# A change to a kernel

A Trainium2 kernel in Tile for eight cores. Each change is traced through the code before it is run; then its result is given, and at the end why.

## The inputs

From the reference program:

~~~python
D_MODEL = 1024
BATCH = 1
SEQ = 256
DEPTH = 2
GRID_W = 64
HEAD_DIM = 64
ROPE_THETA = 10000.0
NEG_INF = -1e30
LN_EPS = 1e-5
A_HEADS = 8
A_KV_HEADS = 2
A_WINDOW = 128
A_BLOCK = 128
B_HEADS = 8
B_KH = 8
B_KW = 16
B_QW = 16
C_HEADS = 4
C_VDIM = 2 * HEAD_DIM
C_BLOCK = 128
D_WIDTH = 512
D_BLOCKS = 8
D_CONV = 4
LRU_C = 8.0
N_BRANCH = 4
BRANCH_W = 512
PEER_HEADS = 8
PEER_KEYS = 128
PEER_N = PEER_KEYS * PEER_KEYS
PEER_QDIM = 256
PEER_TOPK = 16
PEER_CHUNK = 128
ALPHA = (2.0 * DEPTH) ** 0.25
BETA = (8.0 * DEPTH) ** -0.25
A_Q = A_HEADS * HEAD_DIM
A_KV = A_KV_HEADS * HEAD_DIM
B_QKV = B_HEADS * HEAD_DIM
C_QK = C_HEADS * 2 * HEAD_DIM
C_V = C_HEADS * C_VDIM
GATE_COLS = N_BRANCH * D_MODEL
IN_SPLITS = (A_Q, A_KV, A_KV, B_QKV, B_QKV, B_QKV, C_QK, C_QK, C_V, D_WIDTH, D_WIDTH, GATE_COLS)
IN_COLS = A_Q + 2 * A_KV + 3 * B_QKV + 2 * C_QK + C_V + 2 * D_WIDTH + GATE_COLS
kernel_name = 'hybrid_gated_encoder'
~~~

The reference program's inputs, by name, type and shape, before any split over the cores:

~~~text
x: bfloat16 [1, 256, 1024]
c: bfloat16 [1, 1024]
w_ada: bfloat16 [2, 1024, 6144]
b_ada: bfloat16 [2, 6144]
w_in: bfloat16 [2, 1024, 8960]
b_gate: bfloat16 [2, 4096]
a_sink: bfloat16 [2, 8]
b_rpb: bfloat16 [2, 8, 15, 31]
c_lambda: bfloat16 [2, 4, 64]
c_norm_g: bfloat16 [2, 512]
d_conv_w: bfloat16 [2, 4, 512]
d_conv_b: bfloat16 [2, 512]
d_wa: bfloat16 [2, 2, 8, 64, 64]
d_ba: bfloat16 [2, 2, 512]
d_wx: bfloat16 [2, 2, 8, 64, 64]
d_bx: bfloat16 [2, 2, 512]
d_lam: bfloat16 [2, 2, 512]
w_branch: bfloat16 [2, 4, 512, 1024]
w_out: bfloat16 [2, 1024, 1024]
ln_g: bfloat16 [2, 2, 1024]
ln_b: bfloat16 [2, 2, 1024]
p_wq: bfloat16 [2, 1024, 2048]
p_subkeys: bfloat16 [2, 8, 2, 128, 128]
p_u: bfloat16 [2, 16384, 1024]
p_v: bfloat16 [2, 16384, 1024]
~~~

## The kernel

This version passes the check below. Parts that the changes do not touch are left out, as marked.

~~~python
import math
import ml_dtypes
import numpy as np
import concourse.bass as bass
from concourse import mybir
from concourse.kernels.custom_comms import mesh
BF = mybir.dt.bfloat16
F32 = mybir.dt.float32
U32 = mybir.dt.uint32
A = mybir.AluOpType
AF = mybir.ActivationFunctionType
AX = mybir.AxisListType
# ... lines 13 to 16 left out
NEG = -1e30
# ... lines 18 to 38 left out
def _tables():
    bf = ml_dtypes.bfloat16
    ident = np.eye(128)
    rev = np.zeros((128, 128))
# ... lines 43 to 57 left out
    ma = np.where(np.abs(q - k) <= 128, 0.0, NEG)
    ma = np.concatenate([ma, np.zeros((256, 1))], 1).reshape(2, 128, 257).transpose(1, 0, 2)
    cq, ck = (np.arange(128) % 64)[:, None], (np.arange(256) % 64)[None, :]
    cs = np.clip(cq - 8, 0, 48)
    mb = np.where((ck >= cs) & (ck < cs + 16), 0.0, NEG)
    sw = np.arange(128) ^ 32
    sina, sinc = sina[sw], sinc[sw]
    qs = np.concatenate([cosa * 0.125, sina * 0.125, cosa, sina, cosc * 0.125, sinc * 0.125, cosc, sinc], 1)
    perm = np.zeros((128, 128))
# ... lines 67 to 69 left out
    offs, o = [], 0
# ... lines 71 to 75 left out
NC = sum(na * nb for _, na, nb in BLOCKS)
def _positions():
    keys = np.tile(np.arange(128), 2)
    pos = [(a0 + a) * 16 + b for a0, na, nb in BLOCKS for a in range(na) for b in range(nb)]
    return np.tile(np.concatenate([keys, np.tile(pos, 2)]).astype(np.int32), (128, 1))
def kernel(tc, ins, outs):
    nc = tc.nc
    V, S, P, T, SP = nc.vector, nc.scalar, nc.gpsimd, nc.tensor, nc.sync
    pid = SP.partition_id()
    pid2 = SP.snap(pid // 2)
    pid4 = SP.snap(pid // 4)
# ... lines 87 to 96 stand in the diff
        nc.allow_low_precision("bf16 operands"),
        tc.sbuf_pool(name="cst", bufs=1) as cp,
        tc.sbuf_pool(name="wts", bufs=1) as wp,
        tc.sbuf_pool(name="one", bufs=1) as op1,
        tc.sbuf_pool(name="wrk", bufs=1) as wk,
        tc.psum_pool(name="ps", bufs=6) as ps,
        tc.psum_pool(name="pt", bufs=2) as pt,
    ):
        def bank(name):
            return ps.tile([128, 512], F32, tag="b", name=name)
        def tbank(name):
            return pt.tile([128, 1024], BF, tag="t", name=name)
        ctab = cp.tile([128, tab.shape[1]], BF, name="ctab")
        SP.dma_start(out=ctab[:, 0:128], in_=tabd[:, 0:128])
        def tb(i):
            return ctab[:, offs[i][0]:offs[i][1]]
        ident, rev, iota = tb(0), tb(1), tb(3)
        e2 = tb(2).rearrange("p (h m) -> p h m", h=2)
        trig = [(tb(4)[:, i * 512:i * 512 + 256], tb(4)[:, i * 512 + 256:i * 512 + 512]) for i in range(4)]
        mb, perm = tb(6), tb(7)
        ma = tb(5).rearrange("p (h k) -> p h k", h=2)
        o_trig, o_mask = offs[4][0], offs[5][0]
        def columns(out, raw, n):
            tp = tbank("col")
            T.transpose(tp[:, 0:n], raw, ident[0:n, 0:n])
            return V.tensor_copy(out, tp[:, 0:n])
        craw = cp.tile([20, 128], BF, name="craw")
        SP.dma_start(out=craw[0:8, :], in_=ins["c"][0].rearrange("(k p) -> k p", p=128))
        SP.dma_start(out=craw[8:20, :], in_=ins["b_ada"].rearrange("l c -> (l c)").rearrange("(x p) -> x p", p=128))
# ... lines 126 to 133 left out
        vraw = cp.tile([90, 128], BF, name="vraw")
        vT = cp.tile([128, 90], BF, name="vT")
        for j, nm in enumerate(("d_ba", "d_bx", "d_lam")):
# ... lines 137 to 140 left out
        P.dma_start(out=vraw[16:18, :], in_=ins["c_norm_g"][:, :])
        for j, nm in enumerate(("ln_g", "ln_b")):
            P.dma_start(out=vraw[18 + j * 32:50 + j * 32, :], in_=ins[nm].rearrange("l q d -> (l q d)").rearrange("(x p) -> x p", p=128))
        SP.dma_start(out=vraw[82:90, :], in_=ins["b_gate"].rearrange("l c -> (l c)").rearrange("(x c) -> x c", c=1024)[:, bass.ds(pid * 128, 128)])
        lnT = vT[:, 18:82].rearrange("p (j l q k) -> p j l q k", j=2, l=2, q=2)
        def load_ada(l):
            ada = wp.tile([128, 8, 768], BF, tag="ada", name=f"ada{l}")
            src = ins["w_ada"][l].rearrange("(k p) c -> p k c", p=128)
            dm = [SP.dma_start(out=ada[:, :, q * 256:q * 256 + 256], in_=src[:, :, q * 256:q * 256 + 256]) for q in range(3)]
            return ada, dm
        def load_win(l, part, t=None):
            src = ins["w_in"][l].rearrange("(k p) c -> p k c", p=128)
            dm = []
            def ld(o, i):
                dm.append(SP.dma_start(out=o, in_=i))
            if part == 0:
                w = wp.tile([128, 8, 1280], BF, tag="win", name=f"win{l}")
                dd = wp.tile([128, 8, 256], BF, tag="dd", name=f"dd{l}")
                t = (w, dd)
            w, dd = t[:2]
# ... lines 161 to 173 left out
            if part == 3:
                for n in range(4):
                    ld(w[:, :, 768 + n * 128:896 + n * 128], src[:, :, bass.ds(pid * 128 + 4864 + n * 1024, 128)])
            return t, dm
        cn05 = cp.tile([128, 1], F32, name="cn05")
        P.memset(cn05[:], -0.5)
        ones = cp.tile([128, 128], BF, name="ones")
        P.memset(ones[:], 1.0)
        iox = cp.tile([128, 128, 8], BF, name="iox")
        P.iota(iox[:], pattern=[[1, 128], [0, 8]], base=0, channel_multiplier=0, allow_small_or_imprecise_dtypes=True)
        iok = cp.tile([128, 16, 16], BF, name="iok")
        P.iota(iok[:], pattern=[[1, 16], [0, 16]], base=0, channel_multiplier=0, allow_small_or_imprecise_dtypes=True)
        SYNC = mybir.DependencyInfo(mybir.DependencyClass.Sync, mybir.DependencyReason.DATA)
# ... lines 187 to 192 stand in the diff
                gate(dmas[:1], after)
            for d in dmas:
                if len(chained) >= depth:
                    gate([d], chained[-depth])
                chained.append(d)
        def cload(nm, shp, src, out=None, dt=BF):
            t = cp.tile(shp, dt, name=nm)
            return t, SP.dma_start(out=t[:] if out is None else out(t), in_=src)
        def smalls_load():
            d, dm = {}, []
            def ld(nm, shp, src, out=None, dt=BF):
                t, i = cload(nm, shp, src, out, dt)
# ... lines 205 to 211 stand in the diff
            ld("rpb", [7, 2, 31], ins["b_rpb"][:, 0, 4:11, :].rearrange("l r c -> r l c"))
            return d, dm
        def smalls_late():
            d, dm = {}, []
            t, i = cload("sk", [128, 4, 128], ins["p_subkeys"].rearrange("l o q k d -> k (l o q) d"))
            d["sk"] = t
            dm.append(i)
            return d, dm
        def small(l, sr):
            d = {}
            f = lambda nm, shp, dt=BF: cp.tile(shp, dt, name=f"{nm}{l}")
            d["bg"] = f("bg", [128, 4], F32)
            P.tensor_scalar(d["bg"][:], vT[:, 82 + 4 * l:86 + 4 * l], 0.5, 0.0, A.mult, A.add)
            d["cv"] = f("cv", [128, 5], F32)
            P.tensor_copy(d["cv"][:, 0:4], vT[:, 6 + 4 * l:10 + 4 * l])
            P.tensor_copy(d["cv"][:, 4:5], vT[:, 14 + l:15 + l])
            d["bab"] = f("bab", [128, 2], F32)
            P.tensor_scalar(d["bab"][:].unsqueeze(2), vT[:, 0:4].rearrange("p (j l) -> p j l", l=2)[:, :, l:l + 1], 0.5, 0.0, A.mult, A.add)
# ... lines 230 to 234 left out
            P.tensor_scalar(d["cg"][:], vT[:, 16 + l:17 + l], 1.0 - lam_init, 0.0, A.mult, A.add)
            d["ma"] = f("mal", [128, 2, 257])
            P.tensor_copy(d["ma"][:], ma)
            for h in range(2):
                P.tensor_copy(d["ma"][:, h, 256:257], sr["snk"][:, l:l + 1])
# ... lines 240 to 245 left out
            for q in range(2):
                src = bass.AP(base.tensor, base.offset, [[1, 64], [128, 7], [1, 64]])
                SP.dma_start(out=d["bt"][q * 64:q * 64 + 64, q:q + 7, :], in_=src)
            return d
        def small_shared():
            lamt = cp.tile([128, 2, 4, 64], BF, name="lam")
            P.dma_start(out=lamt[:].rearrange("p l a b -> p (l a b)"), in_=ins["c_lambda"].rearrange("l a b -> (l a b)").partition_broadcast(128))
            e = cp.tile([128, 3, 2], F32, name="spe")
            lam = vT[:, 4:6]
            V.tensor_scalar(e[:, 2, :], lam, -1.0, 0.0, A.mult, A.max)
# ... lines 256 to 262 stand in the diff
            S.activation(ls[:], ls[:], AF.Exp)
            S.activation(e[:, 1, :], e[:, 0, :], AF.Ln, bias=1.0)
            V.tensor_add(e[:, 2, :], e[:, 2, :], e[:, 1, :])
            d = {}
            d["nsp"] = cp.tile([128, 2], F32, name="nsp")
            V.tensor_scalar(d["nsp"][:], e[:, 2, :], -4.0, None, A.mult)
            d["nlam"] = cp.tile([128, 2], F32, name="nlam")
            lv = ls[:].rearrange("p (l a) -> p l a", a=2)
            V.tensor_tensor(d["nlam"][:], lv[:, :, 1], lv[:, :, 0], A.subtract)
            for l in range(2):
                li = 0.8 - 0.6 * math.exp(-0.3 * l)
                V.tensor_scalar(d["nlam"][:, l:l + 1], d["nlam"][:, l:l + 1], -li, None, A.add)
            return d
        def small_late(l, sl, d):
            d["lnT"] = [[lnT[:, j, l, q, :] for q in range(2)] for j in range(2)]
            skT = cp.tile([128, 2, 128], BF, name=f"skT{l}")
            for q in range(2):
                tp = tbank("skt")
# ... lines 281 to 283 left out
        def load_mid(l):
            wb = ins["w_branch"][l]
            dm = []
            ab = wp.tile([128, 8, 128], BF, tag="wab", name=f"wab{l}")
# ... lines 288 to 294 left out
            wo = wp.tile([128, 1024], BF, tag="wo", name=f"wo{l}")
            dm.append(SP.dma_start(out=wo[:], in_=ins["w_out"][l]))
            wq = wp.tile([128, 8, 256], BF, tag="wq", name=f"wq{l}")
            dm.append(SP.dma_start(out=wq[:], in_=ins["p_wq"][l].rearrange("(k p) c -> p k c", p=128)))
            return dict(ab=ab, wc=wc, wd=wd, wo=wo, wq=wq), dm
        def load_rows(l, nm, n, bufs):
            ts, dm = [], []
            for c in range(16):
                t = wp.tile([128, 1024], BF, tag=n, bufs=bufs, name=f"{n}{l}_{c}")
                dm.append(SP.dma_start(out=t[:], in_=ins[nm][l, c * 128:(c + 1) * 128, :]))
                ts.append(t)
            return ts, dm
        def make_mod(l, ada):
            m = bank("modps")
# ... lines 309 to 316 stand in the diff
            mm = cp.tile([128, 6, 8], F32, name=f"mm{l}")
            V.tensor_copy(mm[:].rearrange("p j b -> p (j b)").rearrange("p (r c) -> p r c", c=6), mo[:, :, 0:6])
            return mm, i
        def gate_rows(l, mm, j, scale, nm, after=None):
            out = wp.tile([128, 1024], BF, tag="gr" + nm, name=f"gr{nm}{l}")
            dg = wk.tile([128, 8, 128], BF, tag="pbs", bufs=2, name="dg")
            gs = wk.tile([128, 8], BF, tag="gs", name="gs")
            g0 = V.tensor_scalar(gs[:], mm[:, j, :], scale, None, A.mult)
            if after is not None:
                gate([g0], after)
            V.tensor_tensor(dg[:], ident.unsqueeze(1).to_broadcast([128, 8, 128]), gs[:].unsqueeze(2).to_broadcast([128, 8, 128]), A.mult)
            for n in range(2):
                g = bank("grp")
                T.matmul(g[:], ones[:], dg[:, 4 * n:4 * n + 4, :].rearrange("p b e -> p (b e)"), start=True, stop=True)
                S.copy(out[:, n * 512:(n + 1) * 512], g[:])
            return out
# ... lines 333 to 341 left out
        def moments(pp):
# ... lines 343 to 345 left out
            mv = wk.tile([32, 4], F32, tag="mv", name="mv")
# ... lines 347 to 350 left out
        def layer_norm(pp):
            mv = moments(pp)
# ... lines 353 to 358 left out
        def to_cols(xn, g, b, stationary):
            tp = tbank("xtp")
# ... lines 361 to 363 left out
            own = wk.tile([128, 8, 32], F32, tag="gel", name="own")
# ... lines 365 to 369 left out
            rv = rcv[:].rearrange("p r (k h a) -> p k h r a", k=8, h=2)
            hT = None
            if stationary:
                hT = wk.tile([128, 8, 256], BF, tag="hT", name="hT")
# ... lines 374 to 391 left out
        def sum_rows(rcs, xa):
            res = []
            for n in range(2):
                o = bank("xs")
                T.matmul(o[0:32, :], ident[0:32, 0:32], xa[:, n * 512:(n + 1) * 512], start=True, stop=False)
                for h in range(2):
                    last = T.matmul(o[0:32, :], e2[:, h, :], rcs[h][:, n * 512:(n + 1) * 512], start=False, stop=(h == 1))
                res.append(o[0:32, :])
            return res, last
        def keep_warm(src, n):
            b = bank("warm")
            for _ in range(n):
                T.matmul(b[:], src[:, 0:128], src[:, 0:512], start=True, stop=True)
        def proj(out, w, cols, mv, n=128):
            for k in range(8):
# ... lines 407 to 448 stand in the diff
                    T.transpose(tp[:, c * 128:(c + 1) * 128], pn[:, c * 128:(c + 1) * 128], ident)
# ... lines 450 to 554 stand in the diff
            sdd = wk.tile([128, 256], BF, tag="sdd", name="sdd")
# ... lines 556 to 562 stand in the diff
            mx = wk.tile([128, 4, 256], F32, tag="mx", name="mx")
            mt = wk.tile([128, 256], BF, tag="sab", name="mt")
            for n in (2, 0, 1, 3):
                pb = bank("pb")
                o = pb[:, 0:256]
                if n < 2:
                    for r in range(8):
                        T.matmul(o, mid["ab"][n * 64:n * 64 + 64, r, :], rab[n * 64:n * 64 + 64, r, :], start=(r == 0), stop=(r == 7))
                elif n == 2:
                    for h in range(4):
                        T.matmul(o, mid["wc"][:, h, :], rc[:, 2 * h:2 * h + 2, :].rearrange("p a b -> p (a b)"), start=(h == 0), stop=(h == 3))
                else:
                    for r in range(8):
                        last = T.matmul(o, mid["wd"][:, r, :], rd[:, r, :], start=(r == 0), stop=(r == 7))
                V.scalar_tensor_tensor(mx[:, n, :], gt[:, n, :], 1.0, o, A.add, A.mult)
                if n == 0 or n == 1:
                    V.tensor_tensor(mx[:, 2, :], mx[:, 2, :], mx[:, n, :], A.add)
            V.tensor_tensor(mt[:], mx[:, 3, :], mx[:, 2, :], A.add)
            pbs = wk.tile([128, 2, 1024], BF, tag="hT", name="pbb")
            for h in range(2):
                for n in range(2):
                    b = bank("wo")
                    T.matmul(b[:], mt[:, h * 128:(h + 1) * 128], mid["wo"][:, n * 512:(n + 1) * 512], start=True, stop=True)
                    (V.tensor_copy if n == 0 else S.copy)(pbs[:, h, n * 512:(n + 1) * 512], b[:])
            rcb = wk.tile([128, 2, 1024], BF, tag="rcv", name="rcb")
            mesh.tile_mesh_alltoall_device(tc, rcb[:], pbs[:], "R (S a) h c -> S (R a) h c", replica_groups=G)
            rcs = [rcb[:, h, :] for h in range(2)]
            return rcs, last
# ... lines 591 to 594 left out
        def turn(un, c, big=None, both=False):
            tp = tbank("utp")
            for k in range(8):
                T.transpose(tp[:, k * 128:(k + 1) * 128], un[c][:, k * 128:(k + 1) * 128], ident)
            uT = wp.tile([128, 1024], BF, tag="uT", bufs=5, name="uT") if big is None else big[:, c, :]
            for n in range(2):
                (V.tensor_copy if both and n else S.copy)(uT[:, n * 512:(n + 1) * 512], tp[:, n * 512:(n + 1) * 512])
            return uT
        def peer(l, mv, mid, sd, un, pre):
# ... lines 604 to 612 left out
            for q in range(2):
                b = bank("q")
                proj(b[:, 0:256], mid["wq"], q * 128, mv)
                S.copy(qT[:, q, :], b[:, 0:256])
            s = wk.tile([128, 2, 2, 128], F32, tag="gt", name="s")
            v16 = wk.tile([128, 2, 2, 16], F32, tag="v16", bufs=1, name="v16")
            for h in range(2):
                b = bank("sk")
                for q in range(2):
                    marks["scored"] = T.matmul(b[:, q * 128:(q + 1) * 128], qT[:, q, h * 128:(h + 1) * 128], sd["skT"][:, q, :], start=True, stop=True)
                V.scalar_tensor_tensor(s[:, h, :, :].rearrange("p q k -> p (q k)").bitcast(U32), b[:, 0:256].bitcast(U32), 0xFFFFFF80, kpos[:, 0:256], A.bitwise_and, A.bitwise_or)
            for h in range(2):
# ... lines 625 to 631 stand in the diff
            for a0, na, nb in BLOCKS:
                V.tensor_tensor(cand[:, :, o:o + na * nb].rearrange("p h (a b) -> p h a b", b=nb),
                                v16[:, :, 0, a0:a0 + na].unsqueeze(3).to_broadcast([128, 2, na, nb]),
                                v16[:, :, 1, 0:nb].unsqueeze(2).to_broadcast([128, 2, na, nb]), A.add)
# ... lines 636 to 638 left out
            i16 = wk.tile([128, 64], U32, tag="i16", bufs=1, name="i16")
            V.tensor_single_scalar(i16[:], v16[:].rearrange("p h q k -> p (h q k)").bitcast(U32), 127, A.bitwise_and)
            i16f = wk.tile([128, 2, 2, 16], BF, tag="i16f", bufs=1, name="i16f")
            P.tensor_copy(i16f[:].rearrange("p h q k -> p (h q k)"), i16[:])
# ... lines 643 to 647 left out
            sm = wk.tile([128, 2, 2], F32, tag="gsm", bufs=1, name="gsm")
# ... lines 649 to 658 left out
            eqs = wk.tile([128, 2, 2, 16, 16], BF, tag="th", name="eqs")
            for q in range(2):
# ... lines 661 to 665 left out
                if q == 0:
                    V.reciprocal(ge[:, 2], ge[:, 2])
                    V.scalar_tensor_tensor(ge[:, 0], ge[:, 1], 1.0, ge[:, 2], A.add, A.mult)
                    V.reduce_sum(sm[:, 0, :], ge[:, 0], axis=AX.X)
                    V.reciprocal(sm[:, 1, :], sm[:, 0, :])
                    V.tensor_tensor(pk[:, 2], ge[:, 0], sm[:, 1, :].unsqueeze(2).to_broadcast([128, 2, 16]), A.mult)
            tp = tbank("pkt")
            tv = tp[0:16, 0:768].rearrange("p (b t) -> p b t", b=6)
            for v_ in range(3):
                for h in range(2):
                    T.transpose(tv[:, v_ * 2 + h, :], pk[:, v_, h, :], ident)
            pkT = wk.tile([16, 6, 128], BF, tag="th", name="pkT")
# ... lines 678 to 684 stand in the diff
            obs = wk.tile([128, 2, 128, 8], BF, tag="mx", name="obs")
            for h in range(2):
                ws = op1.tile([128, 128, 16], BF, tag="ws", name="ws")
                for cth in range(2):
                    ab_ = slice(cth * 8, cth * 8 + 8)
                    def bc(v_):
                        return pr[:, v_ * 2 + h, ab_].unsqueeze(1).to_broadcast([128, 128, 8])
# ... lines 692 to 695 left out
                    for g in range(2):
                        b = bank("w")
                        for t in range(4):
                            T.matmul(b[:, t * 128:(t + 1) * 128], ob[:, :, g * 4 + t], oa[:, :, g * 4 + t], start=True, stop=True)
                        o = cth * 8 + g * 4
                        marks["ws%d" % h] = S.copy(ws[:, :, o:o + 4].rearrange("p i t -> p t i"), b[:].rearrange("p (t i) -> p t i", t=4))
# ... lines 702 to 708 stand in the diff
            rcs, aw = [], []
            for h in range(2):
                aw.append(wk.tile([128, 16, 128], BF, tag=("rcv", "mx")[h], name="aw"))
                wv = wrs[h][:].rearrange("p r (i a) -> p i r a", a=16)
                for c4 in range(4):
                    cs = slice(c4 * 4, c4 * 4 + 4)
                    av = ag[:, cs, h * 128:(h + 1) * 128].rearrange("p c (r a) -> p c r a", a=16)
                    V.tensor_tensor(aw[h][:, cs, :].rearrange("p c (r a) -> p c r a", a=16), av, wv[:, cs], A.mult)
            def vmm(b, h, c, n):
                T.matmul(b[:], aw[h][:, c, :], vw[c][:, n * 512:(n + 1) * 512], start=(c == 0), stop=(c == 15))
            for h in range(2):
                yb = [bank("y%d" % i) for i in range(2)]
                if h == 0:
                    for c in range(16):
                        vmm(yb[0], h, c, 0)
                        vmm(yb[1], h, c, 1)
                else:
                    for n in range(2):
                        for c in range(16):
                            vmm(yb[n], h, c, n)
                ys = wk.tile([128, 1024], BF, tag="pbs", bufs=2, name="ys")
                for n in range(2):
# ... lines 731 to 748 stand in the diff
        hT = wk.tile([128, 8, 256], BF, tag="hT", name="hT0")
        for k in range(8):
# ... lines 751 to 772 stand in the diff
        d1 += dm_[:-1]
        gate(d1, made)
        chained += d1
        xown = wk.tile([32, 1024], BF, tag="xn", name="xown")
        d6 = []
        for h in range(2):
            d6.append(SP.dma_start(out=xown[h * 16:(h + 1) * 16, :], in_=ins["x"][0][bass.ds(pid * 16 + h * 128, 16), :]))
        sl, dl = smalls_late()
        d6 += dl + dm_[-1:]
        d6.append(SP.dma_start(out=kpos[:], in_=kposd[:, :]))
        rows0, dr = ln_rows(0, 0, ALPHA)
        chain(d6 + dr)
        xa = wk.tile([32, 1024], BF, tag="xa", bufs=2, name="xa0")
# ... lines 786 to 792 stand in the diff
                ada1, da = load_ada(1)
                chain(da + du[4:])
            else:
# ... lines 796 to 806 stand in the diff
            pre += [turn(un, c, big, True) for c in range(6, 8)]
            pp, summed = sum_rows(rcs, xa)
            g2 = gate_rows(l, mods[l], 5, 1.0, "2")
# ... lines 810 to 816 stand in the diff
                vw, dv_ = load_rows(l, "p_v", "v", 16)
                chain(dv_)
            rows1, dr = ln_rows(l, 1, ALPHA)
            if l == 0:
                small_d[1] = small(1, sr)
                small_late(1, sl, small_d[1])
                ag1, ab1 = affine_cols(1, "n", mods[1], 1, 0, small_d[0]["lnT"][0][1], small_d[0]["lnT"][1][1])
                for q in range(4):
                    if q == 0:
                        win, dq = load_win(1, 0)
                        dr += dq
                    else:
                        dr += load_win(1, q, win)[1]
# ... lines 830 to 836 stand in the diff
                chain(du[0:8] + dv_)
                g1 = gate_rows(1, mods[1], 2, 0.5, "1")
            if l == 0:
                keep_warm(rcs[0], 12)
            pp, summed = sum_rows(rcs, xa)
            if l == 0:
                gate(win[2], summed)
# ... lines 844 to 850 stand in the diff
                t = wk.tile([32, 1024], F32, tag="mx", name="fo")
                fo = wk.tile([32, 1024], BF, tag="xa", bufs=2, name="fob")
                for n in range(2):
                    hs = slice(n * 512, n * 512 + 512)
                    V.scalar_tensor_tensor(t[:, hs], pp[n], ms[:, 0:1], rows1[:, 0, hs], A.subtract, A.mult)
                for n in range(2):
                    hs = slice(n * 512, n * 512 + 512)
                    V.scalar_tensor_tensor(fo[:, hs], t[:, hs], ms[:, 3:4], rows1[:, 1, hs], A.mult, A.add)
                fr = wk.tile([128, 2, 1024], BF, tag="hT", name="fr")
                mesh.tile_mesh_allgather_device(tc, fr[:], fo[:], "R (h a) d -> S (R a) h d", sizes={"h": 2}, replica_groups=G)
                SP.dma_start(out=outs[0][0].rearrange("(h p) d -> p h d", p=128), in_=fr[:])
~~~

## The check

Each version is built for the chip and then run in the instruction-level simulator with its race detector on. The run must end, and the outputs must be finite and agree with the reference within bounds. A version can fail by a data race, a semaphore race, a deadlock, NaN or inf, wrong values, a read of memory that it has not written, or a refusal by the build. The simulator fills memory that was never written with NaN and refuses most reads of bytes that still belong to an earlier tile. Tile gives a tile its slot at its first write; tiles of one tag take their slots in the order in which the code first writes them, while other ready work may be reordered; a deadlock over slots is found when the kernel is built. The race detector takes semaphore waits and drains, with what follows from them, as order. Queue order serves between TensorE's matmuls and transposes, except in the row-tile case below; on another engine it does not order a compute instruction's write after an earlier compute instruction's read, whatever the distance. It also counts as data races, when nothing orders them, two engines on one PSUM bank and 32-partition quadrant, reads included; two matmuls from different row tiles of one tiling mode into one bank and quadrant; and two Pool instructions in which different Q7 cores both read or both write the same 16 partitions, the cores being counted from each operand's start partition. A wait on an engine's compute instruction covers its earlier compute instructions. Most reads of SBUF or PSUM bytes last written under another tensor's name are refused, padding included.

## Change 1, to the kernel above

~~~diff
--- before.py
+++ after.py
@@ -87,10 +87,11 @@
     tab, offs = _tables()
     tabd = nc.inline_tensor(tab, name="ktab")
     kposd = nc.inline_tensor(_positions().astype(np.uint32), name="kpos_tab")
-    par_np = np.zeros((8, 128, 2), np.float32)
+    o_qc = offs[4][0] + 1024
+    sel = np.zeros((8, 128, 2, 2, 128), tab.dtype)
     for r in range(8):
-        par_np[r, :, r % 2] = 1.0
-    pard = nc.inline_tensor(par_np, name="kpar")
+        sel[r, :, :, r % 2, :] = tab[:, o_qc:o_qc + 512].reshape(128, 2, 2, 128)[:, :, r % 2, :]
+    seld = nc.inline_tensor(sel.reshape(8, 128, 512), name="ksel")
     scr = nc.dram_tensor("rpb_scr", [2, 7, 128], BF)
     with (
         nc.allow_non_contiguous_dma(reason="small vectors"),
@@ -187,6 +188,10 @@
         def gate(dmas, after):
             for d in dmas:
                 tc.add_manual_dep(d.ins, after.ins.name, SYNC, reason="dma window")
+        mls = []
+        for l in range(2):
+            mls.append(cp.tile([128, 8], F32, name=f"ml{l}"))
+            P.memset(mls[l][:], 0.0)
         chained = []
         def chain(dmas, after=None, depth=3):
             if after is not None:
@@ -205,7 +210,6 @@
                 d[nm] = t
                 dm.append(i)
                 return t
-            ld("par", [128, 2], pard[bass.ds(pid, 1)].rearrange("o p c -> p (o c)"), dt=F32)
             for j, nm in enumerate(("d_wa", "d_wx")):
                 ld("w" + nm, [64, 2, 2, 64], ins[nm].rearrange("l d o i j -> i (l d o) j"), out=lambda t: t[:].rearrange("i l d j -> i (l d) j"))
             ld("snk", [128, 2], ins["a_sink"].rearrange("l o -> (l o)").partition_broadcast(128))
@@ -256,7 +260,7 @@
             V.scalar_tensor_tensor(e[:, 0, :], e[:, 2, :], -2.0, lam, A.mult, A.subtract)
             S.activation(e[:, 0, :], e[:, 0, :], AF.Exp)
             tv = lamt[:].rearrange("p l (a b) c -> p (l a) b c", b=2)
-            pr = wk.tile([128, 4, 64], F32, tag="gel", name="lpr")
+            pr = wk.tile([128, 4, 64], F32, tag="pnc", name="lpr")
             ls = cp.tile([128, 4], F32, name="lsm")
             V.tensor_tensor(pr[:], tv[:, :, 0, :], tv[:, :, 1, :], A.mult)
             V.reduce_sum(ls[:], pr[:], axis=AX.X)
@@ -309,8 +313,7 @@
             for c in range(6):
                 for k in range(8):
                     T.matmul(m[:, c:c + 1], ada[:, k, c * 128:(c + 1) * 128], cact[:, k:k + 1], start=(k == 0), stop=(k == 7))
-            ml = cp.tile([128, 8], F32, name=f"ml{l}")
-            P.memset(ml[:], 0.0)
+            ml = mls[l]
             i = V.tensor_tensor(ml[:, 0:6], m[:, 0:6], bada[:, l, :], A.add)
             mo = cp.tile([128, 8, 8], F32, name=f"mod{l}")
             mesh.tile_mesh_allgather_device(tc, mo[:], ml[:], "R p f -> S p R f", replica_groups=G)
@@ -407,42 +410,25 @@
                 T.matmul(out, w[:, k, cols:cols + n], mv(k), start=(k == 0), stop=(k == 7))
         def attention(l, mv, hT, win, sd, late, wo):
             w, dd = win[:2]
-            def rope(c0, ti, nm, halves=False):
+            def rope_in(c0):
                 b = bank("rp")
-                bv = b[:].rearrange("p (a t) -> p a t", a=2)
-                proj(bv[:, 0, :], w, c0, mv)
+                proj(b[:, 0:256], w, c0, mv)
+                return b
+            def rope_trig(b, ti):
                 t1 = wk.tile([128, 256], BF, tag="t1", bufs=3, name="t1")
                 t2 = wk.tile([128, 256], BF, tag="t2", bufs=3, name="t2")
-                V.tensor_tensor(t1[:], bv[:, 0, :], trig[ti][0], A.mult)
-                V.tensor_tensor(t2[:], bv[:, 0, :], trig[ti][1], A.mult)
-                n = 128 if halves else 256
-                ops = [(m, t[:, o:o + n]) for o in range(0, 256, n) for m, t in ((ident, t1), (perm, t2))]
-                for k, (m, t) in enumerate(ops):
-                    T.matmul(bv[:, 1, 0:n], m, t, start=(k == 0), stop=(k == len(ops) - 1))
+                V.tensor_tensor(t1[:], b[:, 0:256], trig[ti][0], A.mult)
+                V.tensor_tensor(t2[:], b[:, 0:256], trig[ti][1], A.mult)
+                return t1, t2
+            def rope_out(b, t, nm, n=256):
+                ops = [(m, x[:, o:o + n]) for o in range(0, 256, n) for m, x in ((ident, t[0]), (perm, t[1]))]
+                for k, (m, x) in enumerate(ops):
+                    T.matmul(b[:, 256:256 + n], m, x, start=(k == 0), stop=(k == len(ops) - 1))
                 o = wk.tile([128, n], BF, tag="o" + nm, name="o" + nm)
-                S.copy(o[:], bv[:, 1, 0:n])
+                S.copy(o[:], b[:, 256:256 + n])
                 return o
-            db = bank("dp")
-            dv = db[:].rearrange("p (a t) -> p a t", a=2)
-            proj(dv[:, 0, :], dd, 0, mv)
-            proj(dv[:, 1, :], dd, 128, mv)
-            xd = wk.tile([128, 259], F32, tag="xd", name="xd")
-            P.memset(xd[:, 0:2], 0.0)
-            P.memset(xd[:, 258:259], 0.0)
-            begun = V.tensor_copy(xd[:, 2:258], dv[:, 0, :])
-            qs = rope(256, 2, "qs", True)
-            kc = rope(384, 3, "kc")
-            gel = wk.tile([128, 256], F32, tag="gel", name="gel")
-            S.activation(gel[:], dv[:, 1, :], AF.Gelu_apprx_tanh)
-            cv = sd["cv"]
-            ex = []
-            def softmax(sps, n, nm, bufs):
-                m = wk.tile([128, 4], F32, tag="sm" + nm, bufs=bufs, name="sm")
-                V.tensor_reduce(m[:, 0:1], sps, AX.X, A.max, negate=True)
-                p = wk.tile([128, 257], BF, tag="pr" + nm, bufs=bufs, name="pr")
-                ex.append(S.activation(p[:, 0:n], sps, AF.Exp, bias=m[:, 0:1], accum_out=m[:, 2:3]))
-                V.reciprocal(m[:, 3:4], m[:, 2:3])
-                return p, m
+            def exps(p, m, k, sps, n):
+                S.activation(p[:, 0:n], sps, AF.Exp, bias=m[:, k:k + 1], accum_out=m[:, k + 2:k + 3])
             def transp(pn):
                 tp = tbank("ptp")
                 for c in range(2):
@@ -450,105 +436,155 @@
                 o = wk.tile([128, 256], BF, tag="pT", bufs=3, name="pT")
                 V.tensor_copy(o[:], tp[:, 0:256])
                 return o
-            def scores(h, br):
-                sb = bank("sc")
+            def weigh(pT, h, br):
                 lo = br * 64
-                if br == 0:
-                    n = 257
-                    T.matmul(sb[:, 0:257], ident, sd["ma"][:, h, :], start=True, stop=False)
-                else:
-                    n = 256
-                    T.matmul(sb[:, 0:256], ident, mb, start=True, stop=False)
-                    T.matmul(sb[:, 0:256], rev, sd["bt"][:].rearrange("p a b -> p (a b)")[:, (3 - 2 * h) * 64:(3 - 2 * h) * 64 + 256], start=False, stop=False)
-                T.matmul(sb[:, 0:256], qab[lo:lo + 64, h * 128:(h + 1) * 128], kab[lo:lo + 64, :], start=False, stop=True)
-                p, m = softmax(sb[:, 0:n], n, "a", 4)
-                pn = wk.tile([128, 256], BF, tag="pn", bufs=4, name="pn")
-                V.tensor_scalar(pn[:], p[:, 0:256], m[:, 3:4], None, A.mult)
-                return pn
-            def weigh(oab, h, br, pn):
-                lo = br * 64
-                pT = transp(pn)
                 for c in range(2):
                     T.matmul(oab[lo:lo + 64, h * 128:(h + 1) * 128], vt[:, c, lo:lo + 64], pT[:, c * 128:(c + 1) * 128], start=(c == 0), stop=(c == 1))
             gt = wk.tile([128, 4, 256], BF, tag="gt", name="gt")
-            def out_gate(n):
-                gb = bank("gt")
-                proj(gb[:, 0:256], w, 768 + n * 128, mv)
-                S.activation(gt[:, n, :], gb[:, 0:256], AF.Tanh, scale=0.5, bias=sd["bg"][:, n:n + 1])
-            pr = []
-            for mm_ in range(2):
-                sb = bank("sc")
-                T.matmul(sb[:, 0:256], qs[mm_ * 64:mm_ * 64 + 64, :], kc[mm_ * 64:mm_ * 64 + 64, :], start=True, stop=True)
-                pr.append(softmax(sb[:, 0:256], 256, "c%d" % mm_, 1))
+            gbs = {}
+            def gate_in(n):
+                if n % 2 == 0:
+                    gbs[n // 2] = bank("gt")
+                proj(gbs[n // 2][:, (n % 2) * 256:(n % 2) * 256 + 256], w, 768 + n * 128, mv)
+            def gate_out(n):
+                S.activation(gt[:, n, :], gbs[n // 2][:, (n % 2) * 256:(n % 2) * 256 + 256], AF.Tanh, scale=0.5, bias=sd["bg"][:, n:n + 1])
+            cv = sd["cv"]
             xc = wk.tile([128, 256], F32, tag="xc", name="xc")
-            V.tensor_scalar(xc[:], xd[:, 0:256], cv[:, 0:1], cv[:, 4:5], A.mult, A.add)
-            for j in range(1, 4):
-                V.scalar_tensor_tensor(xc[:], xd[:, j:j + 256], cv[:, j:j + 1], xc[:], A.mult, A.add)
+            def conv(j):
+                if j == 0:
+                    V.tensor_scalar(xc[:], xd[:, 0:256], cv[:, 0:1], cv[:, 4:5], A.mult, A.add)
+                else:
+                    V.scalar_tensor_tensor(xc[:], xd[:, j:j + 256], cv[:, j:j + 1], xc[:], A.mult, A.add)
+            rm = wk.tile([128, 3], F32, tag="rm", name="rm")
+            S.activation(rm[0:1, 0:1], cn05[0:1, :], AF.Exp)
+            xd = wk.tile([128, 259], F32, tag="xd", name="xd")
+            P.memset(xd[:, 0:2], 0.0)
+            P.memset(xd[:, 258:259], 0.0)
+            bq, bk = rope_in(256), rope_in(384)
+            tq = rope_trig(bq, 2)
+            qs = rope_out(bq, tq, "qs", 128)
+            db = bank("dp")
+            proj(db[:, 0:256], dd, 0, mv)
+            tk = rope_trig(bk, 3)
+            kc = rope_out(bk, tk, "kc")
+            begun = V.tensor_copy(xd[:, 2:258], db[:, 0:256])
+            bqa = rope_in(0)
+            sb = bank("sc")
+            for i in range(2):
+                T.matmul(sb[:, i * 256:i * 256 + 256], qs[i * 64:i * 64 + 64, :], kc[i * 64:i * 64 + 64, :], start=True, stop=True)
+            conv(0)
+            conv(1)
+            mc = wk.tile([128, 6], F32, tag="mc", name="mc")
+            pc = wk.tile([128, 2, 256], BF, tag="pc", name="pc")
+            V.tensor_reduce(mc[:, 0:2], sb[:].rearrange("p (a k) -> p a k", a=2), AX.X, A.max, negate=True)
+            for i in range(2):
+                exps(pc[:, i, :], mc, i, sb[:, i * 256:i * 256 + 256], 256)
+            bka = rope_in(128)
+            tqa = rope_trig(bqa, 0)
+            qab = rope_out(bqa, tqa, "qab")
+            tka = rope_trig(bka, 1)
+            vb = bank("vp")
+            vt = wk.tile([128, 2, 256], BF, tag="vt", name="vt")
+            for h in range(2):
+                for k in range(8):
+                    T.matmul(vb[:, h * 256:(h + 1) * 256], hT[:, k, h * 128:(h + 1) * 128], w[:, k, 512:768], start=(k == 0), stop=(k == 7))
+                if h == 0:
+                    kab = rope_out(bka, tka, "kab")
+            S.copy(vt[:].rearrange("p h c -> p (h c)"), vb[:])
+            conv(2)
+            conv(3)
             xcb = wk.tile([64, 256], BF, tag="xcb", name="xcb")
             V.tensor_copy(xcb[:], xc[0:64, :])
-            vt = wk.tile([128, 2, 256], BF, tag="vt", name="vt")
-            vb = bank("vp")
-            for h in range(2):
-                for k in range(8):
-                    T.matmul(vb[:, h * 256:(h + 1) * 256], hT[:, k, h * 128:(h + 1) * 128], w[:, k, 512:768], start=(k == 0), stop=(k == 7))
-            S.copy(vt[:].rearrange("p h c -> p (h c)"), vb[:])
-            qab = rope(0, 0, "qab")
-            kab = rope(128, 1, "kab")
-            V.tensor_scalar(pr[1][1][:, 3:4], pr[1][1][:, 3:4], sd["nlam"], None, A.mult)
+            V.reciprocal(mc[:, 4:6], mc[:, 2:4])
+            V.tensor_scalar(mc[:, 5:6], mc[:, 5:6], sd["nlam"], None, A.mult)
             pn = wk.tile([128, 256], F32, tag="pnc", name="pnc")
-            V.tensor_scalar(pn[:], pr[0][0][:, 0:256], pr[0][1][:, 3:4], None, A.mult)
+            V.tensor_scalar(pn[:], pc[:, 0, :], mc[:, 4:5], None, A.mult)
             pd = wk.tile([128, 256], BF, tag="pdc", name="pdc")
-            V.scalar_tensor_tensor(pd[:], pr[1][0][:, 0:256], pr[1][1][:, 3:4], pn[:], A.mult, A.add)
+            V.scalar_tensor_tensor(pd[:], pc[:, 1, :], mc[:, 5:6], pn[:], A.mult, A.add)
+            sa = [None, None]
+            btf = sd["bt"][:].rearrange("p a b -> p (a b)")
+            def score_a(h):
+                sa[h] = bank("sca")
+                T.matmul(sa[h][:, 0:257], ident, sd["ma"][:, h, :], start=True, stop=False)
+                T.matmul(sa[h][:, 0:256], qab[0:64, h * 128:(h + 1) * 128], kab[0:64, :], start=False, stop=True)
+            score_a(0)
+            sbb = bank("scb")
+            for h in range(2):
+                o = sbb[:, h * 256:h * 256 + 256]
+                T.matmul(o, ident, mb, start=True, stop=False)
+                T.matmul(o, rev, btf[:, (3 - 2 * h) * 64:(3 - 2 * h) * 64 + 256], start=False, stop=False)
+                T.matmul(o, qab[64:128, h * 128:(h + 1) * 128], kab[64:128, :], start=False, stop=True)
+            score_a(1)
+            rb = bank("lru")
+            rv = rb[:].rearrange("p (a t) -> p a t", a=2)
+            for j in range(2):
+                T.matmul(rv[:, j, :], sd["wab"][j], xcb[:], start=True, stop=True)
             pT = transp(pd)
+            gate_in(0)
+            th = wk.tile([128, 2, 256], F32, tag="th", name="th")
+            tl = wk.tile([128, 256], F32, tag="tl", name="tl")
+            aa = wk.tile([128, 256], F32, tag="aa", name="aa")
+            S.activation(th[:, 0, :], rv[:, 0, :], AF.Tanh, scale=0.5, bias=sd["bab"][:, 0:1])
+            S.activation(aa[:], th[:, 0, :], AF.Exp, scale=sd["nsp"], bias=sd["nsp"])
+            S.activation(tl[:], th[:, 0, :], AF.Tanh, scale=sd["nsp"], bias=sd["nsp"])
+            z = wk.tile([128, 256], F32, tag="z2", name="z2")
+            P.tensor_tensor(z[:], aa[:], aa[:], A.mult)
+            m4 = wk.tile([128, 2, 6], F32, tag="m4", name="m4")
+            pa = wk.tile([128, 4, 257], BF, tag="pra", name="pra")
+            pn4 = wk.tile([128, 4, 256], BF, tag="pn", name="pn")
+            V.tensor_reduce(m4[:, 0, 0:1], sa[0][:, 0:257], AX.X, A.max, negate=True)
+            exps(pa[:, 0, :], m4[:, 0], 0, sa[0][:, 0:257], 257)
+            V.tensor_reduce(m4[:, 1, 0:2], sbb[:].rearrange("p (a k) -> p a k", a=2), AX.X, A.max, negate=True)
+            for h in range(2):
+                exps(pa[:, 2 + h, :], m4[:, 1], h, sbb[:, h * 256:h * 256 + 256], 256)
+            V.tensor_reduce(m4[:, 0, 1:2], sa[1][:, 0:257], AX.X, A.max, negate=True)
+            exps(pa[:, 1, :], m4[:, 0], 1, sa[1][:, 0:257], 257)
             oc = bank("oc")
             for c in range(2):
                 T.matmul(oc[:, 0:128], pT[:, c * 128:(c + 1) * 128], vt[:, c, 128:256], start=(c == 0), stop=(c == 1))
+            gate_in(1)
             jk = wk.tile([128, 128], F32, tag="jk", name="jk")
-            rm = wk.tile([128, 3], F32, tag="rm", name="rm")
             S.activation(jk[:], oc[:, 0:128], AF.Square, accum_out=rm[:, 0:1])
+            V.scalar_tensor_tensor(z[:], z[:], 1.0, tl[:], A.add, A.mult)
+            S.activation(th[:, 1, :], rv[:, 1, :], AF.Tanh, scale=0.5, bias=sd["bab"][:, 1:2])
+            sq = wk.tile([128, 256], F32, tag="sq", name="sq")
+            S.activation(sq[:], z[:], AF.Sqrt, scale=-0.25)
             V.tensor_scalar(rm[:, 1:2], rm[:, 0:1], 1.0 / 128, EPS, A.mult, A.add)
             P.tensor_tensor(rm[:, 2:3], rm[:, 1:2], cn05[:], A.pow)
-            on = wk.tile([128, 128], BF, tag="on", name="on")
-            V.tensor_scalar(on[:], oc[:, 0:128], rm[:, 2:3], None, A.mult)
-            rb = bank("lru")
-            rv = rb[:].rearrange("p (a t) -> p a t", a=2)
-            th = wk.tile([128, 2, 256], F32, tag="th", name="th")
-            for j in range(2):
-                T.matmul(rv[:, j, :], sd["wab"][j], xcb[:], start=True, stop=True)
-                S.activation(th[:, j, :], rv[:, j, :], AF.Tanh, scale=0.5, bias=sd["bab"][:, j:j + 1])
-            tl = wk.tile([128, 256], F32, tag="tl", name="tl")
-            S.activation(tl[:], th[:, 0, :], AF.Tanh, scale=sd["nsp"], bias=sd["nsp"])
-            out_gate(2)
-            p00, p01 = scores(0, 0), scores(0, 1)
-            tp = tbank("octp")
-            T.transpose(tp[:, 0:128], on[:], ident)
-            sc = wk.tile([128, 128], BF, tag="scs", name="scs")
-            V.tensor_scalar(sc[:], tp[:, 0:128], sd["cg"][:], None, A.mult)
+            for h, k in ((0, 0), (1, 0), (1, 1), (0, 1)):
+                V.reciprocal(m4[:, h, 4 + k:5 + k], m4[:, h, 2 + k:3 + k])
+                V.tensor_scalar(pn4[:, 2 * h + k, :], pa[:, 2 * h + k, 0:256], m4[:, h, 4 + k:5 + k], None, A.mult)
+                if (h, k) == (0, 0):
+                    on = wk.tile([128, 128], BF, tag="on", name="on")
+                    V.tensor_scalar(on[:], oc[:, 0:128], rm[:, 2:3], None, A.mult)
+                if (h, k) == (1, 0):
+                    tp = tbank("octp")
+                    T.transpose(tp[:, 0:128], on[:], ident)
+                    pA = transp(pn4[:, 0, :])
+                    sc = wk.tile([128, 128], BF, tag="scs", name="scs")
+                    V.tensor_scalar(sc[:], tp[:, 0:128], sd["cg"][:], None, A.mult)
             rc = wk.tile([128, 8, 128], BF, tag="xr", bufs=2, name="rc")
             mesh.tile_mesh_allgather_device(tc, rc[:], sc[:], "R p f -> S p R f", replica_groups=G)
-            p10, p11 = scores(1, 0), scores(1, 1)
-            aa = wk.tile([128, 256], F32, tag="aa", name="aa")
-            S.activation(aa[:], th[:, 0, :], AF.Exp, scale=sd["nsp"], bias=sd["nsp"])
-            z = wk.tile([128, 256], F32, tag="z2", name="z2")
-            P.tensor_tensor(z[:], aa[:], aa[:], A.mult)
-            V.scalar_tensor_tensor(z[:], z[:], 1.0, tl[:], A.add, A.mult)
+            oab = bank("oab")
+            weigh(pA, 0, 0)
             ix = wk.tile([128, 256], F32, tag="ix", name="ix")
             V.scalar_tensor_tensor(ix[:], th[:, 1, :], 1.0, xc[:], A.add, A.mult)
-            sq = wk.tile([128, 256], F32, tag="sq", name="sq")
-            gate([S.activation(sq[:], z[:], AF.Sqrt, scale=-0.25)], ex[-1])
-            S.activation(rm[0:1, 1:2], sq[0:1, 0:1], AF.Gelu_apprx_tanh)
             P.tensor_tensor(ix[:], sq[:], ix[:], A.mult)
-            oab = bank("oab")
-            weigh(oab, 0, 0, p00)
-            weigh(oab, 0, 1, p01)
-            out_gate(0)
-            weigh(oab, 1, 0, p10)
-            weigh(oab, 1, 1, p11)
+            gate_in(2)
+            pB = transp(pn4[:, 2, :])
+            weigh(pB, 0, 1)
+            pB = transp(pn4[:, 3, :])
+            pA = transp(pn4[:, 1, :])
+            weigh(pB, 1, 1)
+            weigh(pA, 1, 0)
+            gb = bank("dg")
+            proj(gb[:, 0:256], dd, 128, mv)
+            gel = wk.tile([128, 256], F32, tag="gel", name="gel")
+            S.activation(gel[:], gb[:, 0:256], AF.Gelu_apprx_tanh)
             sab = wk.tile([128, 256], BF, tag="sab", name="sab")
             V.tensor_copy(sab[:], oab[:, 0:256])
             rab = op1.tile([128, 8, 256], BF, tag="ws", name="rab")
             mesh.tile_mesh_allgather_device(tc, rab[:], sab[:], "R p f -> S p R f", replica_groups=G)
-            out_gate(1)
             hh = wk.tile([128, 256], F32, tag="z2", name="hh")
             V.tensor_tensor_scan(hh[0:64, :], aa[0:64, :], ix[0:64, :], 0.0, A.mult, A.add)
             V.tensor_tensor_scan(hh[64:128, ::-1], aa[64:128, ::-1], ix[64:128, ::-1], 0.0, A.mult, A.add)
@@ -556,7 +592,9 @@
             ended = V.tensor_tensor(sdd[:], hh[:], gel[:], A.mult)
             rd = op1.tile([128, 8, 256], BF, tag="wr", name="rd", bufs=2)
             mesh.tile_mesh_allgather_device(tc, rd[:], sdd[:], "R p f -> S p R f", replica_groups=G)
-            out_gate(3)
+            gate_in(3)
+            for n in (2, 0, 1, 3):
+                gate_out(n)
             V.tensor_tensor(wo[:], wo[:], late()[:], A.mult)
             return rab, rc, rd, gt, begun, ended
         def mix_out(l, rab, rc, rd, gt, mid):
@@ -625,7 +663,7 @@
                 for q in range(2):
                     tmp = wk.tile([128, 128], F32, tag="tk", name="tk")
                     top16(s[:, h, q, :], v16[:, h, q, :], tmp[:])
-            for c in range(9):
+            for c in range(10):
                 hidden(c)
             cand = wk.tile([128, 2, NC], F32, tag="cand", bufs=1, name="cand")
             o = 0
@@ -678,7 +716,7 @@
             marks["picked"] = V.tensor_copy(pkT[:], tv)
             pr = wk.tile([128, 6, 16], BF, tag="pr", bufs=1, name="pr")
             mesh.tile_mesh_alltoall_device(tc, pr[:], pkT[:], "R k b (S a) -> S (R k) b a", replica_groups=G)
-            for c in range(9, 11):
+            for c in range(10, 12):
                 hidden(c)
             wrs = []
             oas = wk.tile([128, 2, 128, 8], BF, tag="hT", name="oas")
@@ -702,7 +740,7 @@
                 wr = op1.tile([128, 8, 256], BF, tag="wr", bufs=2, name="wr")
                 mesh.tile_mesh_alltoall_device(tc, wr[:], ws[:].rearrange("p (s i) t -> p s (i t)", s=8), "R p S f -> S p R f", replica_groups=G)
                 wrs.append(wr)
-                for c in ((11, 12, 13), (14, 15))[h]:
+                for c in ((12, 13), (14, 15))[h]:
                     hidden(c)
             return wrs, ag, marks
         def experts(wrs, ag, vw, g2r):
@@ -731,18 +769,18 @@
                     V.tensor_tensor(ys[:, n * 512:(n + 1) * 512], yb[n][:], g2r[:, n * 512:(n + 1) * 512], A.mult)
                 rcs.append(exchange_half(ys))
             return rcs
-        ada0, _ = load_ada(0)
         x0 = op1.tile([128, 2, 1024], BF, tag="ws", name="x0")
         SP.dma_start(out=x0[:], in_=ins["x"][0].rearrange("(h p) d -> p h d", p=128))
+        ada0, _ = load_ada(0)
         win, _ = load_win(0, 0)
         kpos = cp.tile([128, 256 + 2 * NC], U32, name="kpos")
-        mm0, made = make_mod(0, ada0)
         xT = op1.tile([128, 8, 256], BF, tag="wr", bufs=2, name="xT")
         for h in range(2):
             tp = tbank("x0t")
             for k in range(8):
                 T.transpose(tp[:, k * 128:(k + 1) * 128], x0[:, h, k * 128:(k + 1) * 128], ident)
             (V.tensor_copy if h else S.copy)(xT[:, :, h * 128:(h + 1) * 128], tp[:].rearrange("p (k t) -> p k t", k=8))
+        mm0, made = make_mod(0, ada0)
         mods = [mm0]
         s10 = cp.tile([128, 8], F32, name="s10")
         V.tensor_scalar(s10[:], mm0[:, 1, :], 1.0, None, A.add)
@@ -751,22 +789,20 @@
             if k in (2, 5):
                 S.activation(hT[:, k, :], xT[:, k, :], AF.Identity, scale=s10[:, k:k + 1], bias=mm0[:, 0, k:k + 1])
             else:
-                V.tensor_scalar(hT[:, k, :], xT[:, k, :], s10[:, k:k + 1], mm0[:, 0, k:k + 1], A.mult, A.add)
+                ready = V.tensor_scalar(hT[:, k, :], xT[:, k, :], s10[:, k:k + 1], mm0[:, 0, k:k + 1], A.mult, A.add)
         mv = lambda k, hT=hT: hT[:, k, :]
-        gate([columns(vT[:], vraw[:], 90)], made)
+        gate([columns(vT[:], vraw[:], 90)], ready)
         sr = small_shared()
         _, d1 = load_win(0, 1, win)
-        d1.append(SP.dma_start(out=ctab[:, o_trig:o_mask], in_=tabd[:, o_trig:o_mask]))
+        d1.insert(1, SP.dma_start(out=ctab[:, o_qc:o_qc + 512], in_=seld[bass.ds(pid, 1)].rearrange("o p c -> p (o c)")))
+        d1.insert(3, SP.dma_start(out=ctab[:, o_qc + 512:o_mask], in_=tabd[:, o_qc + 512:o_mask]))
+        d1.append(SP.dma_start(out=ctab[:, o_trig:o_qc], in_=tabd[:, o_trig:o_qc]))
         d1.append(SP.dma_start(out=ctab[:, o_mask:], in_=tabd[:, o_mask:]))
         sv, dv_ = smalls_load()
         sr.update(sv)
-        par = sr["par"]
         d1 += dv_
         d1.append(SP.dma_start(out=ctab[:, 128:o_trig], in_=tabd[:, 128:o_trig]))
         d1 += load_win(0, 2, win)[1]
-        for i in range(2):
-            for h in range(2):
-                V.tensor_scalar(trig[2][i][:, h * 128:(h + 1) * 128], trig[2][i][:, h * 128:(h + 1) * 128], par[:, h:h + 1], None, A.mult)
         small_d = [small(0, sr), None]
         d1 += load_win(0, 3, win)[1]
         mid, dm_ = load_mid(0)
@@ -786,7 +822,8 @@
         V.tensor_scalar(xa[:], xown[:], ALPHA, None, A.mult)
         for l in range(2):
             sd = small_d[l]
-            *br, begun, ended = attention(l, mv, hT, win, sd, (lambda: gate_rows(0, mods[0], 2, 0.5, "1")) if l == 0 else (lambda: g1), mid["wo"])
+            with tc.manual_schedule(engines={mybir.EngineType.PE, mybir.EngineType.Activation, mybir.EngineType.DVE}):
+                *br, begun, ended = attention(l, mv, hT, win, sd, (lambda: gate_rows(0, mods[0], 2, 0.5, "1", ready)) if l == 0 else (lambda: g1), mid["wo"])
             if l == 0:
                 un, du = load_rows(l, "p_u", "un", 8)
                 chain(du[0:4])
@@ -796,11 +833,15 @@
                 chain(du[8:])
                 rows0, dr = ln_rows(l, 0, ALPHA)
                 chain(dr)
-            rcs, mixed = mix_out(l, *br, mid)
+            big = wp.tile([128, 10, 1024], BF, tag="win", name="big")
+            n0 = 0 if l == 0 else 4
+            order = tc.manual_schedule(engines={mybir.EngineType.PE, mybir.EngineType.Activation, mybir.EngineType.DVE})
+            with order:
+                pre = [turn(un, c, big, True) for c in range(n0)]
+                rcs, mixed = mix_out(l, *br, mid)
             if l == 0:
                 small_late(0, sl, small_d[0])
-            big = wp.tile([128, 10, 1024], BF, tag="win", name="big")
-            pre = [turn(un, c, big, True) for c in range(6)]
+            pre += [turn(un, c, big, True) for c in range(n0, 6)]
             if l == 0:
                 mm1, _ = make_mod(1, ada1)
                 mods.append(mm1)
@@ -810,7 +851,7 @@
             xn = layer_norm(pp)
             ag, ab = affine_cols(l, "p", mods[l], 4, 3, sd["lnT"][0][0], sd["lnT"][1][0])
             mvp, _, sent = to_cols(xn, ag, ab, False)
-            pre += [turn(un, c, big) for c in range(8, 10)]
+            pre += [turn(un, c, big) for c in range(8, 10)] + [turn(un, c) for c in range(10, 12)]
             xa = residual(xn, rows0, sent)
             wrs, act, marks = peer(l, mvp, mid, sd, un, pre)
             if l == 0:
@@ -830,7 +871,8 @@
                 mid, dm_ = load_mid(1)
                 dr += dm_
             chain(dr)
-            rcs = experts(wrs, act, vw, g2)
+            with tc.manual_schedule(engines={mybir.EngineType.PE, mybir.EngineType.DVE}):
+                rcs = experts(wrs, act, vw, g2)
             if l == 0:
                 un, du = load_rows(1, "p_u", "un", 8)
                 vw, dv_ = load_rows(1, "p_v", "v", 16)
@@ -844,7 +886,7 @@
                 keep_warm(rcs[0], 6)
                 xn = layer_norm(pp)
                 mv, hT, sent = to_cols(xn, ag1, ab1, True)
-                keep_warm(rcs[1], 14)
+                keep_warm(rcs[1], 24)
                 xa = residual(xn, rows1, sent)
             else:
                 ms = moments(pp)
~~~

### Trace

1. Hunks in order.
 - `kpar` becomes `ksel`, a [8,128,512] inline table; `o_qc = offs[4][0] + 1024`.
 - `mls`, two [128,8] F32 tiles zeroed early by Pool; `make_mod` uses them.
 - The `par` load is dropped; `lpr` moves from tag `gel` to `pnc`.
 - `attention` is rewritten: split rope, banks `rp`, `dp`, `sc`, `vp`, `sca`, `scb`, `lru`, `gt`, `oc`, `oab`, `dg`, and tiles `mc`, `pc`, `m4`, `pra`, `pn`, `rm`.
 - `hidden` ranges become 0-9, 10-11, 12-13, 14-15.
 - Preamble: `x0` load first, `make_mod` later, trig loads split, `ready` as gate.
 - `manual_schedule` around `attention`, early `turn`s plus `mix_out`, and `experts`; two more `uT` turns; `keep_warm` 24.

2. `ksel`. The slice `tab[:, o_qc:o_qc + 512]` is two tables (cos, sin) of 256 columns. `reshape(128, 2, 2, 128)[:, :, r % 2, :]` has shape (128,2,128), as does the target `sel[r, :, :, r % 2, :]`. The other half stays zero. Formerly a 0/1 `par` multiplied the same halves of `trig[2]`. For r=3, half 1 is kept both ways. The loads cover `o_trig:o_qc`, `o_qc:o_qc+512`, `o_qc+512:o_mask` and `o_mask:`; with `0:128` and `128:o_trig` there is no gap. Closed.

3. `mls`. `P.memset(mls[l][:], 0.0)` precedes the write of columns 0:6 and the allgather of all 8; columns 6:8 are therefore written. `cp` has one slot per name. Closed.

4. `lpr` under `pnc`: [128,4,64] F32 is 1024 bytes, as is `pn` [128,256] F32. Its last reader is the `reduce_sum` in `small_shared`, long before `pn` is written. Closed.

5. Rope banks. Could VectorE read `b[:, 0:256]` while TensorE writes `b[:, 256:512]`? `rope_out` multiplies `t[0]` and `t[1]`, which both reads of the bank produce, so the matmuls come after them. For `qs`, n=128 gives four matmuls into 256:384, start only on k=0. All are K=128. `S.copy` follows. Closed.

6. Slots of tag `b`, six of them, with PE, ACT and DVE held in order. First writes: bq, bk, db, bqa, sb, bka fill six. vb needs bq, freed by the `qs` copy. sca0 and scb can take bk (after `kc`) and db (after `begun`), sca1 can take sb (after both `exps`), lru bqa (after `qab`), gt bka (after `kab`), oc vb (after the `vt` copy). All those readers stand earlier in code order. `oab` takes sca0, freed by the first `exps`. The second gt and `dg` take further freed banks. No cycle in the printed order.

7. Slots of tag `t`, two of them: `octp` and the `ptp` of `pA` are live together; `pA` is copied, then `sc` reads `octp`. The next `transp` comes after both. `pT` has three: pA, then pB, pB, pA; the first pA is read by `weigh(pA, 0, 0)` before the fourth write needs a slot. Closed.

8. The bank `sb`:
 `for i in range(2): T.matmul(sb[:, i * 256:i * 256 + 256], qs[i * 64:i * 64 + 64, :], kc[i * 64:i * 64 + 64, :], start=True, stop=True)`.
 Trip i=0: operands at SBUF partitions 0-63, K=64, so row tile 0; output is partitions 0-127, columns 0-255. Trip i=1: operands at partitions 64-127, K=64, so row tile 64; output is partitions 0-127, columns 256-511. `bank` is [128,512] F32, exactly 2 KiB, so both outputs are one bank, and both cover all four quadrants.
 Before the change `sb = bank("sc")` stood inside the loop over `mm_`, giving each row tile its own bank. Now it stands outside.

9. Does anything order the two? Disjoint columns do not help: the PSUM page of the Trainium skill says different row tiles may not access one bank at the same time, and records that two TensorE writes from different row tiles of one tiling mode into one bank and quadrant raise the collision error. The two are adjacent on TensorE in the code. Both read `qs` and `kc`, whose last writes are the earlier `S.copy` calls, so trip 1 waits for nothing newer than trip 0 does. No reader stands between them: `V.tensor_reduce(mc[:, 0:2], ...)` follows both. `manual_schedule` fixes issue order only; queue order between TensorE instructions does not serve across row tiles of one tiling mode in one bank and quadrant, and Tile adds no semaphore between these two TensorE writes to one tile. The suspicion holds, in both layers and on every core.

10. Same test on the other shared banks. `scb`: per h, two K=128 matmuls, then `qab[64:128]`, so its only K=64 tiles are row 64. `sca`: only row 0. `lru`: `wab[j]` with `xcb` [64,256], whose operands for both j use the same moving partitions 0-63. `oab`: `weigh` is K=128 into column halves. `gt`: K=128 into two halves, read only by `gate_out` after `gate_in(3)`. The `sc` bank is alone.

11. The score groups: in `scb` h=1's start clears the bits of the bank, but h=0's group has already stopped and the data stay. In `sca` the 257-column start is followed by a 256-column add. Values are fine.

12. Softmax scalars. `exps` writes `m[:, k+2]`: `mc` gets 2 and 3, reciprocals 4:6; `m4[:,h]` gets 2+k, reciprocal 4+k. Layout agrees: `pa` index 2h+k, with h the branch and k the 128-query half. `weigh(pB, 0, 1)` takes `pn4` 2, `weigh(pB, 1, 1)` takes 3, `weigh(pA, 1, 0)` takes 1. Correct. `rm[0:1, 0:1]` is written by a warming Exp and later overwritten by the Square accumulator.

13. Remaining places. `hidden` covers 0 to 15 once; `pre` grows to twelve entries, two of them in five-slot `uT`. The body of `hidden` is left out, so its indexing cannot be followed. `big` takes tag `win` after `gate_in(3)`, the last reader of `w`; the early four `turn`s of layer 1 come after that in order. `gate([g0], ready)` and `gate([columns(...)], ready)` point to an instruction already issued. No build refusal shows: the operands are SBUF or PSUM on VectorE and ScalarE, and Pool touches only `aa`, `z`, `rm`, `sq`, `ix` in SBUF.

14. Weighing: no slot cycle or refusal is visible at build, and the values are sound. The certain fault is step 8: two K=64 matmuls from row tiles 0 and 64 into bank `sc`, ordered by the queue alone. It is met early in layer 0's attention, on any schedule. The forecast is a data race reported on that PSUM bank.

Verdict before the run: it fails with a data race (chance of passing: 4 in 100).

### Result

The version failed with a data race.

~~~text
concourse.bass_interp.WorkerRaceCondition: Worker process crashed during simulation: 1 (exit code 1), 2 (exit code 1), 3 (exit code 1), 4 (exit code 1), 5 (exit code 1), 6 (exit code 1), 7 (exit code 1), 8 (exit code 1)
Worker 1 raised bass_rust.PsumBankConflict: PSUM bank conflict (core 0): PE WRITE(sc_413) and the earlier PE WRITE(sc_413) both use PSUM bank 2, partitions 0-31, and nothing orders them: the earlier instruction is PE instruction #210 and engine PE is only synchronized with PE instructions through #192. PSUM collision: two Tensor Engine matmuls from different row tiles (stationary operands at SBUF partitions 0 and 64, tiling mode 64x128) write the same PSUM bank quadrant (partitions 0-127 and 0-127) without ordering. The PE array runs different row tiles of one tiling mode concurrently; on trn2 [cut]
Prior Instruction I-414 :  PE Matmult wait:S[Activation_88]>=10 out=[dt.float32@sc_413_set:[[512, 128], [1, 256]]] in=[dt.bfloat16@okc_401_set:[[256, 64], [1, 256]], dt.bfloat16@oqs_384_set:[[128, 64], [1, 128]]] start_tensor_calc=True stop_tensor_calc=True tile_size=(64, 128) tile_position=(0, 0) ldweights=False  layer=timed_kernel
Current Instruction I-415 :  PE Matmult out=[dt.float32@sc_413_set+256:[[512, 128], [1, 256]]] in=[dt.bfloat16@okc_401_set+16384:[[256, 64], [1, 256]], dt.bfloat16@oqs_384_set+8192:[[128, 64], [1, 128]]] start_tensor_calc=True stop_tensor_calc=True tile_size=(64, 128) tile_position=(64, 0) ldweights=False  update:S[PE_88]+=10 layer=timed_kernel
Prior Instruction Traceback:
File "kernel.py", line 826, in kernel
*br, begun, ended = attention(l, mv, hT, win, sd, (lambda: gate_rows(0, mods[0], 2, 0.5, "1", ready)) if l == 0 else (lambda: g1), mid["wo"])
File "kernel.py", line 474, in attention
T.matmul(sb[:, i * 256:i * 256 + 256], qs[i * 64:i * 64 + 64, :], kc[i * 64:i * 64 + 64, :], start=True, stop=True)
~~~

## Trying a fix

Steps 8 and 9 found it: prior I-414 has row position 0 and writes columns 0-255 of `sc_413`; current I-415 has row position 64 and writes from +256, with no wait. The repair gives each row tile its own bank, hence its own `tensor_reduce`.

~~~diff
--- before.py
+++ after.py
@@ -470,14 +470,15 @@
             begun = V.tensor_copy(xd[:, 2:258], db[:, 0:256])
             bqa = rope_in(0)
-            sb = bank("sc")
+            scs = []
             for i in range(2):
-                T.matmul(sb[:, i * 256:i * 256 + 256], qs[i * 64:i * 64 + 64, :], kc[i * 64:i * 64 + 64, :], start=True, stop=True)
+                scs.append(bank("sc"))
+                T.matmul(scs[i][:, 0:256], qs[i * 64:i * 64 + 64, :], kc[i * 64:i * 64 + 64, :], start=True, stop=True)
             conv(0)
             conv(1)
             mc = wk.tile([128, 6], F32, tag="mc", name="mc")
             pc = wk.tile([128, 2, 256], BF, tag="pc", name="pc")
-            V.tensor_reduce(mc[:, 0:2], sb[:].rearrange("p (a k) -> p a k", a=2), AX.X, A.max, negate=True)
             for i in range(2):
-                exps(pc[:, i, :], mc, i, sb[:, i * 256:i * 256 + 256], 256)
+                V.tensor_reduce(mc[:, i:i + 1], scs[i][:, 0:256], AX.X, A.max, negate=True)
+                exps(pc[:, i, :], mc, i, scs[i][:, 0:256], 256)
             bka = rope_in(128)
             tqa = rope_trig(bqa, 0)
~~~

Two live tiles of tag `b` never share a bank, so the row tiles no longer meet. The extra tile shifts the six slots: `bka` now needs `bq`, `vb` and `sca` take `bk` and `db`, `scb` and the second `sca` take the two `sc` slots, and `lru` takes `bqa`. Each last reader stands earlier in the code, so the fixed order should not deadlock. The remaining risk is a later fault in the unrun attention, `turn` or `experts` schedules. Chance of passing: 77 in 100.

The patched version passed the check.

The patched version passed, so the run confirms separate banks for the two row tiles and bears out the forecast that the shifted slots build without deadlock; it was not run on a chip. The patch cures the fault and adds no wait between the two matmuls. It gives up the shared `sc` bank and the single `tensor_reduce` over both halves. No other printed bank needs mending.

## Why change 1 failed

Queue order does not serve across row tiles of one tiling mode in one bank and quadrant, as the check states; the PSUM page of the Trainium skill, quoting the vendor's tiling guide, says software must keep such writes apart. Before the change `bank("sc")` stood inside the loop over `mm_`, which protected these matmuls. A chip is harmed too: that page measures error 1004 for such writes at four or more fp32 columns per matmul.

The trace in hindsight. Steps 8 and 9 decided it. Step 7 is false: "`pT` has three: pA, then pB, pB, pA" omits `pT = transp(pd)`, so five are written per call. The fourth write can take the slot of the `pd` copy, freed by the `oc` matmuls, and the fifth can take the first pA's. Step 13 is false: "Pool touches only `aa`, `z`, `rm`, `sq`, `ix`" leaves out `xd`, which two memsets write, and `cn05`, which the pow reads. Step 5 gives a false reason: the first matmul of `rope_out` reads only `t[0]`, so data alone does not hold it behind the VectorE read that makes `t[1]`; Tile does, because it orders two engines on one bank of a tensor. None of these touches the verdict. Step 13 left the body of `hidden` open, a left-out part; the patched version leaves the shown uses unchanged and passes. The failing run stopped in its first race, so layer 1's repeat was not shown.

To carry over. When a change packs matmuls from different row tiles of one tiling mode (here K=64, reading SBUF partitions 0-63 and 64-127) into one PSUM tile, check whether the outputs share a bank and quadrant: disjoint columns and queue order do not separate different row tiles. If they share one, give each row tile its own bank or put a wait between them.
